# Top-k threshold search, low 16 bits: an eight-maximum shortcut with a conditional full search replaces the unconditional bit search

A Trainium2 kernel in Tile, reviewed for correctness before it was run.

## The reference

~~~python
import math
import jax, jax.numpy as jnp
from jax import lax
import numpy as np
D_MODEL = 1024
BATCH = 1
SEQ = 1024
DEPTH = 2
D_CONV = 512
CONV_WIDTH = 31
N_HEADS = 8
D_HEAD_OUT = 64
D_ATTN = N_HEADS * D_HEAD_OUT
D_MIX = D_CONV + D_ATTN
Q_LORA = 256
KV_LORA = 128
N_IDX_HEADS = 8
D_IDX = 64
TOPK_MAX = 256
N_BUCKETS = 32
MAX_DISTANCE = 128
Q_BLOCK = 128
EPS = 1e-6
SPLIT_SIZES = (D_CONV, D_CONV, D_CONV, Q_LORA, KV_LORA, D_IDX, N_IDX_HEADS, D_ATTN)
D_IN_PROJ = sum(SPLIT_SIZES)
def rmsnorm(x, g):
    xf = x.astype(jnp.float32)
    y = xf * lax.rsqrt(jnp.mean(xf * xf, axis=-1, keepdims=True) + EPS)
    return (y * g.astype(jnp.float32)).astype(x.dtype)
def layernorm(x, g, b):
    xf = x.astype(jnp.float32)
    mu = jnp.mean(xf, axis=-1, keepdims=True)
    var = jnp.mean(jnp.square(xf - mu), axis=-1, keepdims=True)
    y = (xf - mu) * lax.rsqrt(var + EPS)
    return (y * g.astype(jnp.float32) + b.astype(jnp.float32)).astype(x.dtype)
def t5_bucket(n):
    max_exact = N_BUCKETS // 2
    n = jnp.maximum(n, 0)
    nf = jnp.maximum(n, 1).astype(jnp.float32)
    large = max_exact + (jnp.log(nf / max_exact) / math.log(MAX_DISTANCE / max_exact)
                         * (N_BUCKETS - max_exact)).astype(jnp.int32)
    large = jnp.minimum(large, N_BUCKETS - 1)
    return jnp.where(n < max_exact, n, large)
def conformer_conv(u_val, u_gate, conv_w, conv_b, ln_g, ln_b, w_pw2):
    a = u_val * jax.nn.sigmoid(u_gate)
    y = lax.conv_general_dilated(
        a, conv_w[:, None, :].astype(a.dtype), window_strides=(1,),
        padding=[(CONV_WIDTH - 1, 0)], dimension_numbers=("NWC", "WIO", "NWC"),
        feature_group_count=D_CONV) + conv_b
    y = jax.nn.silu(layernorm(y, ln_g, ln_b))
    return y @ w_pw2
def dsa_attention(c_q, c_kv, k_idx, w_idx, q_norm_g, w_uq, w_qidx, kv_norm_g, w_uv, rel_bias):
    B, L, _ = c_q.shape
    k_top = min(TOPK_MAX, L // 4)
    cq = rmsnorm(c_q, q_norm_g)
    q = (cq @ w_uq).reshape(B, L, N_HEADS, KV_LORA)
    q_idx = (cq @ w_qidx).reshape(B, L, N_IDX_HEADS, D_IDX)
    kv = rmsnorm(c_kv, kv_norm_g)
    w = w_idx.astype(jnp.float32) * (N_IDX_HEADS ** -0.5 * D_IDX ** -0.5)
    k_idx_f = k_idx.astype(jnp.float32)
    nb = L // Q_BLOCK
    key_pos = jnp.arange(L)
    def to_blocks(a):
        return a.reshape(B, nb, Q_BLOCK, *a.shape[2:]).swapaxes(0, 1)
    def block_fn(args):
        blk, q_b, qi_b, w_b = args
        t_pos = blk * Q_BLOCK + jnp.arange(Q_BLOCK)
        s_raw = jnp.einsum("bthd,bsd->bths", qi_b.astype(jnp.float32), k_idx_f)
        score = jnp.einsum("bth,bths->bts", w_b, jax.nn.relu(s_raw))
        causal = key_pos[None, :] <= t_pos[:, None]
        score = jnp.where(causal[None], score, -jnp.inf)
        _, sel = lax.top_k(score, k_top)
        kv_sel = jax.vmap(lambda kv_b, i_b: kv_b[i_b])(kv, sel)
        logits = jnp.einsum("bthc,btkc->bthk", q_b, kv_sel).astype(jnp.float32) * (KV_LORA ** -0.5)
        dist = t_pos[None, :, None] - sel
        bias = jnp.moveaxis(rel_bias[t5_bucket(dist)], -1, 2)
        logits = logits + bias.astype(jnp.float32)
        valid = (dist >= 0)[:, :, None, :]
        probs = jax.nn.softmax(jnp.where(valid, logits, -jnp.inf), axis=-1)
        return jnp.einsum("bthk,btkc->bthc", probs.astype(kv.dtype), kv_sel)
    o = lax.map(block_fn, (jnp.arange(nb), to_blocks(q), to_blocks(q_idx), to_blocks(w)))
    o = o.swapaxes(0, 1).reshape(B, L, N_HEADS, KV_LORA)
    o = jnp.einsum("bshc,hcd->bshd", o, w_uv)
    return o.reshape(B, L, D_ATTN)
def first_inputs(seed: int = 0) -> dict:
    key = jax.random.key(seed)
    ks = jax.random.split(key, 24)
    f32 = jnp.float32
    nrm = lambda k, shape, s: jax.random.normal(k, shape, f32) * s
    return {
        "x": nrm(ks[0], (BATCH, SEQ, D_MODEL), 1.0),
        "c": nrm(ks[1], (BATCH, D_MODEL), 1.0),
        "w_ada": nrm(ks[2], (DEPTH, D_MODEL, 3 * D_MODEL), D_MODEL ** -0.5),
        "b_ada": nrm(ks[3], (DEPTH, 3 * D_MODEL), 0.02),
        "g_pre": 1.0 + nrm(ks[4], (DEPTH, D_MODEL), 0.05),
        "w_in": nrm(ks[5], (DEPTH, D_MODEL, D_IN_PROJ), D_MODEL ** -0.5),
        "conv_w": nrm(ks[6], (DEPTH, CONV_WIDTH, D_CONV), CONV_WIDTH ** -0.5),
        "conv_b": nrm(ks[7], (DEPTH, D_CONV), 0.02),
        "conv_ln_g": 1.0 + nrm(ks[8], (DEPTH, D_CONV), 0.05),
        "conv_ln_b": nrm(ks[9], (DEPTH, D_CONV), 0.02),
        "w_pw2": nrm(ks[10], (DEPTH, D_CONV, D_CONV), D_CONV ** -0.5),
        "q_norm_g": 1.0 + nrm(ks[11], (DEPTH, Q_LORA), 0.05),
        "w_uq": nrm(ks[12], (DEPTH, Q_LORA, N_HEADS * KV_LORA), Q_LORA ** -0.5),
        "w_qidx": nrm(ks[13], (DEPTH, Q_LORA, N_IDX_HEADS * D_IDX), Q_LORA ** -0.5),
        "kv_norm_g": 1.0 + nrm(ks[14], (DEPTH, KV_LORA), 0.05),
        "w_uv": nrm(ks[15], (DEPTH, N_HEADS, KV_LORA, D_HEAD_OUT), KV_LORA ** -0.5),
        "rel_bias": nrm(ks[16], (N_BUCKETS, N_HEADS), 0.5),
        "w_out": nrm(ks[17], (DEPTH, D_MIX, D_MODEL), D_MIX ** -0.5),
        "g_post": 1.0 + nrm(ks[18], (DEPTH, D_MODEL), 0.05),
    }
def first_block(x, c, w_ada, b_ada, g_pre, w_in, conv_w, conv_b, conv_ln_g, conv_ln_b, w_pw2,
              q_norm_g, w_uq, w_qidx, kv_norm_g, w_uv, rel_bias, w_out, g_post):
    offsets = [int(v) for v in np.cumsum(SPLIT_SIZES)[:-1]]
    c_act = jax.nn.silu(c)
    for l in range(DEPTH):
        mod = c_act @ w_ada[l] + b_ada[l]
        shift, scale, gate = jnp.split(mod, 3, axis=-1)
        h = rmsnorm(x, g_pre[l]) * (1.0 + scale[:, None, :]) + shift[:, None, :]
        p = h @ w_in[l]
        u_val, u_gate, g_conv, c_q, c_kv, k_idx, w_idx, g_attn = jnp.split(p, offsets, axis=-1)
        y_conv = conformer_conv(u_val, u_gate, conv_w[l], conv_b[l], conv_ln_g[l], conv_ln_b[l],
                                w_pw2[l]) * jax.nn.silu(g_conv)
        y_attn = dsa_attention(c_q, c_kv, k_idx, w_idx, q_norm_g[l], w_uq[l], w_qidx[l],
                               kv_norm_g[l], w_uv[l], rel_bias) * jax.nn.silu(g_attn)
        y = jnp.concatenate([y_conv, y_attn], axis=-1) @ w_out[l]
        x = x + gate[:, None, :] * rmsnorm(y, g_post[l])
    return x
DEPTH_2 = 1
D_RG = D_MODEL
RG_BLOCK_W = 256
RG_BLOCKS = D_RG // RG_BLOCK_W
CONV_W = 4
RG_C = 8.0
HG_EXPAND = 128
HG_HEADS = D_MODEL // HG_EXPAND
HG_DK = HG_EXPAND
HG_DV = D_MODEL // HG_HEADS
HG_CHUNK = 32
F_MIN = 1e-30
D_FF = 4 * D_MODEL
NORM_EPS = 1e-6
SPLIT_SIZES_2 = (D_RG, D_RG, HG_HEADS * HG_DK, HG_HEADS * HG_DK, HG_HEADS * HG_DV, HG_HEADS * HG_DV, D_MODEL, D_MODEL)
D_IN = sum(SPLIT_SIZES_2)
SPLIT_POINTS = tuple(np.cumsum(SPLIT_SIZES_2)[:-1].tolist())
def rms_norm(x, gain):
    xf = x.astype(jnp.float32)
    y = xf * lax.rsqrt(jnp.mean(xf * xf, axis=-1, keepdims=True) + NORM_EPS)
    return (y * gain.astype(jnp.float32)).astype(x.dtype)
def causal_depthwise_conv(x, w, b):
    y = lax.conv_general_dilated(
        x, w[:, None, :].astype(x.dtype), window_strides=(1,),
        padding=((CONV_W - 1, 0),), dimension_numbers=('NWC', 'WIO', 'NWC'),
        feature_group_count=x.shape[-1])
    return y + b.astype(x.dtype)
def rg_lru(x, w_r, b_r, w_i, b_i, lam):
    B_, S_, _ = x.shape
    xf = x.astype(jnp.float32)
    xb = xf.reshape(B_, S_, RG_BLOCKS, RG_BLOCK_W)
    r = jax.nn.sigmoid(jnp.einsum('bsnj,njk->bsnk', xb, w_r.astype(jnp.float32)).reshape(B_, S_, D_RG) + b_r.astype(jnp.float32))
    i = jax.nn.sigmoid(jnp.einsum('bsnj,njk->bsnk', xb, w_i.astype(jnp.float32)).reshape(B_, S_, D_RG) + b_i.astype(jnp.float32))
    log_a = -RG_C * r * jax.nn.softplus(-lam.astype(jnp.float32))
    a = jnp.exp(log_a)
    u = jnp.sqrt(jnp.maximum(-jnp.expm1(2.0 * log_a), 0.0)) * (i * xf)
    def combine(left, right):
        a1, b1 = left
        a2, b2 = right
        return a1 * a2, a2 * b1 + b2
    _, h = lax.associative_scan(combine, (a, u), axis=1)
    return h.astype(x.dtype)
def hgrn2_chunkwise(q, k, log_f, v):
    B_, S_, H, DK = q.shape
    DV = v.shape[-1]
    n_chunks = S_ // HG_CHUNK
    def to_chunks(t):
        return t.reshape(B_, n_chunks, HG_CHUNK, H, t.shape[-1]).transpose(1, 0, 3, 2, 4)
    causal = jnp.tril(jnp.ones((HG_CHUNK, HG_CHUNK), dtype=bool))
    def step(state, chunk):
        qc, kc, lfc, vc = chunk
        cum = jnp.cumsum(lfc, axis=2)
        o_inter = jnp.einsum('bhtk,bhkv->bhtv', qc * jnp.exp(cum), state)
        rel = cum[:, :, :, None, :] - cum[:, :, None, :, :]
        decay = jnp.where(causal[:, :, None], jnp.exp(jnp.minimum(rel, 0.0)), 0.0)
        scores = jnp.einsum('bhtsk,bhsk->bhts', qc[:, :, :, None, :] * decay, kc)
        o_intra = jnp.einsum('bhts,bhsv->bhtv', scores, vc)
        last = cum[:, :, -1, :]
        k_to_end = kc * jnp.exp(jnp.minimum(last[:, :, None, :] - cum, 0.0))
        state = jnp.exp(last)[..., None] * state + jnp.einsum('bhsk,bhsv->bhkv', k_to_end, vc)
        return state, o_inter + o_intra
    state0 = jnp.zeros((B_, H, DK, DV), jnp.float32)
    _, o = lax.scan(step, state0, (to_chunks(q), to_chunks(k), to_chunks(log_f), to_chunks(v)))
    return o.transpose(1, 0, 3, 2, 4).reshape(B_, S_, H, DV)
def hybrid_mixer(h, lower_bound, w_in, conv_w, conv_b, w_r, b_r, w_i, b_i, lam, hg_norm, w_out):
    B_, S_, _ = h.shape
    proj = h @ w_in
    xa, ga, q, f, v, g, m_a, m_b = jnp.split(proj, SPLIT_POINTS, axis=-1)
    xa = causal_depthwise_conv(xa, conv_w, conv_b)
    y_a = rg_lru(xa, w_r, b_r, w_i, b_i, lam) * jax.nn.gelu(ga)
    qf = jax.nn.silu(q.astype(jnp.float32)).reshape(B_, S_, HG_HEADS, HG_DK)
    zf = f.astype(jnp.float32).reshape(B_, S_, HG_HEADS, HG_DK)
    lb = lower_bound.reshape(HG_HEADS, HG_DK)
    sig = jax.nn.sigmoid(zf)
    f_gate = lb + (1.0 - lb) * sig
    log_f = jnp.log(jnp.maximum(f_gate, F_MIN))
    kf = (1.0 - lb) * jax.nn.sigmoid(-zf)
    vf = v.astype(jnp.float32).reshape(B_, S_, HG_HEADS, HG_DV)
    o = rms_norm(hgrn2_chunkwise(qf, kf, log_f, vf), hg_norm)
    y_b = o.reshape(B_, S_, HG_HEADS * HG_DV).astype(h.dtype) * jax.nn.silu(g)
    y = jax.nn.sigmoid(m_a) * y_a + jax.nn.sigmoid(m_b) * y_b
    return y @ w_out
def second_inputs(seed: int = 0) -> dict:
    key = jax.random.key(seed)
    ks = jax.random.split(key, 20)
    f32 = jnp.float32
    nrm = lambda k, shape, scale: jax.random.normal(k, shape, f32) * scale
    a_c = jax.random.uniform(ks[10], (DEPTH_2, D_RG), f32, minval=0.9, maxval=0.999)
    a0 = a_c ** (1.0 / RG_C)
    lam = jnp.log(a0) - jnp.log1p(-a0)
    return {
        'x': jax.random.normal(ks[0], (BATCH, SEQ, D_MODEL), f32),
        'lb_logits': nrm(ks[1], (DEPTH_2, HG_HEADS * HG_DK), 0.1),
        'norm_mix': 1.0 + nrm(ks[2], (DEPTH_2, D_MODEL), 0.02),
        'w_in': nrm(ks[3], (DEPTH_2, D_MODEL, D_IN), D_MODEL ** -0.5),
        'conv_w': nrm(ks[4], (DEPTH_2, CONV_W, D_RG), CONV_W ** -0.5),
        'conv_b': nrm(ks[5], (DEPTH_2, D_RG), 0.02),
        'w_r': nrm(ks[6], (DEPTH_2, RG_BLOCKS, RG_BLOCK_W, RG_BLOCK_W), RG_BLOCK_W ** -0.5),
        'b_r': nrm(ks[7], (DEPTH_2, D_RG), 0.02),
        'w_i': nrm(ks[8], (DEPTH_2, RG_BLOCKS, RG_BLOCK_W, RG_BLOCK_W), RG_BLOCK_W ** -0.5),
        'b_i': nrm(ks[9], (DEPTH_2, D_RG), 0.02),
        'lam': lam,
        'hg_norm': 1.0 + nrm(ks[11], (DEPTH_2, HG_DV), 0.02),
        'w_out': nrm(ks[12], (DEPTH_2, D_MODEL, D_MODEL), D_MODEL ** -0.5),
        'norm_mlp': 1.0 + nrm(ks[13], (DEPTH_2, D_MODEL), 0.02),
        'w_up': nrm(ks[14], (DEPTH_2, D_MODEL, D_FF), D_MODEL ** -0.5),
        'w_down': nrm(ks[15], (DEPTH_2, D_FF, D_MODEL), D_FF ** -0.5),
        'norm_final': 1.0 + nrm(ks[16], (D_MODEL,), 0.02),
    }
def second_block(x, lb_logits, norm_mix, w_in, conv_w, conv_b, w_r, b_r, w_i, b_i, lam, hg_norm, w_out, norm_mlp, w_up, w_down, norm_final):
    sm = jax.nn.softmax(lb_logits.astype(jnp.float32), axis=0)
    lower_bounds = jnp.clip(jnp.cumsum(sm, axis=0) - sm[0], 0.0, 1.0)
    for l in range(DEPTH_2):
        h = rms_norm(x, norm_mix[l])
        x = x + hybrid_mixer(h, lower_bounds[l], w_in[l], conv_w[l], conv_b[l], w_r[l], b_r[l],
                             w_i[l], b_i[l], lam[l], hg_norm[l], w_out[l])
        h = rms_norm(x, norm_mlp[l])
        x = x + jnp.square(jax.nn.relu(h @ w_up[l])) @ w_down[l]
    return rms_norm(x, norm_final)
def setup_inputs(seed=0):
    out = dict(first_inputs(seed))
    for name, value in second_inputs(seed + 1).items():
        if name != "x":
            out[name + "_2"] = value
    return out
def reference(
    x, c, w_ada, b_ada, g_pre, w_in, conv_w, conv_b, conv_ln_g, conv_ln_b, w_pw2, q_norm_g,
    w_uq, w_qidx, kv_norm_g, w_uv, rel_bias, w_out, g_post, lb_logits_2, norm_mix_2, w_in_2,
    conv_w_2, conv_b_2, w_r_2, b_r_2, w_i_2, b_i_2, lam_2, hg_norm_2, w_out_2, norm_mlp_2,
    w_up_2, w_down_2, norm_final_2,
):
    x = first_block(
        x, c, w_ada, b_ada, g_pre, w_in, conv_w, conv_b, conv_ln_g, conv_ln_b, w_pw2, q_norm_g,
        w_uq, w_qidx, kv_norm_g, w_uv, rel_bias, w_out, g_post,
    )
    return second_block(
        x, lb_logits_2, norm_mix_2, w_in_2, conv_w_2, conv_b_2, w_r_2, b_r_2, w_i_2, b_i_2,
        lam_2, hg_norm_2, w_out_2, norm_mlp_2, w_up_2, w_down_2, norm_final_2,
    )
_drawn_inputs = setup_inputs
def setup_inputs(seed=0):
    import zlib
    import numpy as np
    out = dict(_drawn_inputs(seed))
    spreads = {}
    factors = {'conv_b': 2.841,
     'conv_ln_b': 3.891,
     'q_norm_g': 3.692,
     'norm_mix_2': 3.859,
     'b_r_2': 55.567,
     'b_i_2': 28.669,
     'hg_norm_2': 23.253,
     'norm_mlp_2': 12.406,
     'norm_final_2': 7.409,
     'conv_b_2': 5.228}
    for name, (base, spread) in spreads.items():
        noise = np.random.default_rng([zlib.crc32(name.encode()), seed]).standard_normal(out[name].shape)
        drawn = base * np.exp(spread * noise) if base else spread * noise
        out[name] = __import__('jax').numpy.asarray(drawn.astype(out[name].dtype))
    for name, factor in factors.items():
        out[name] = (out[name] * factor).astype(out[name].dtype)
    return out
~~~

## The kernel before

This version passed the check below.

Parts that the change does not touch are left out, as marked.

~~~python
import math
from itertools import chain
from contextlib import ExitStack
import numpy as np
import concourse.bass as bass
import concourse.tile as tile
from concourse import mybir
F32 = mybir.dt.float32
F32R = mybir.dt.float32r
I32 = mybir.dt.int32
U8 = mybir.dt.uint8
BF = mybir.dt.bfloat16
I16 = mybir.dt.int16
U16 = mybir.dt.uint16
AF = mybir.ActivationFunctionType
OP = mybir.AluOpType
PSUM = bass.MemoryType.PSUM
T = 1024
D = 1024
NKT = 8
NTB = 8
DIN = 2504
TAPS = 31
HEADS = 8
TOPK = 256
UNITS = 16
PLAIN = 2
UP_AHEAD = 4
DOWN_AHEAD = 2
EPS = 1e-6
BIG = 1e30
PAGE = 1024
NPAGES = 50
CWORDS = 1500
NOWN = 4
FILL = (2, 2)
AHEAD = ((8, 3), (8, 3))
LAG = (1, 1, 1)
ON_PE = (0, 1)
PRIOR = ((-30, 0, 0, -200, 100, 0, 0, -30, 60, 0, 0, 0, 0), (-30, 0, 0, -200, 100, 0, 0, -30, 60, 0, 0, 0, 0))
LAST = 6
HG_AHEAD = 1
HG_PRIOR = (-100, 0, 0, 0)
HG_ORDER = [(0, (3072, 2048))] + [x for h in range(8) for x in ([(h + 1, (3072, 2048))] if h < 7 else []) + [(h, (5120, 7168))]]
MODS = ([(0, 2)], [(1, 1)], [(1, 0), (1, 2)], [])
RATES = ((1.0, 2.0, 0.2, 3.0, 0.5, 0.2, 0.54, 0.15, 1.2, 0.6, 0.32), (1.0, 2.0, 0.2, 3.0, 0.5, 0.2, 0.54, 0.15, 1.2, 0.6, 0.32))
GATES = ((2, 5, 1), (2, 5, 1))
GROUPS = ((([2], [3, 4]), ([5, 6], [7])), (([2], [3, 4]), ([5, 6], [7])))
def weave(*gens, bg=()):
    runs = [[g, 0, n] for g, n in gens]
    due = [0.0] * len(bg)
    while runs:
        r = min(runs, key=lambda r: r[1] / r[2])
        try:
            next(r[0])
            r[1] += 1
        except StopIteration:
            runs.remove(r)
        for i, (g, rate) in enumerate(bg):
            due[i] += rate
            while due[i] >= 1.0:
                due[i] -= 1.0
                next(g, None)
def cut(ap, *sh):
    if len(sh) == 2:
        return ap.rearrange("p (a b) -> p a b", a=sh[0])
    if len(sh) == 3:
        return ap.rearrange("p (a b c) -> p a b c", a=sh[0], b=sh[1])
    return ap
# ... lines 70 to 72 left out
def prior(tc, g, offset):
    while True:
        with tc.high_priority(offset):
            if next(g, g) is g:
                return
# ... lines 78 to 81 left out
class Stream:
# ... lines 83 to 85 left out
    def fill(self, n):
        while self.srcs and len(self.q) < n:
            self.q.append(self.K.wsplit(self.srcs.pop(0), self.kt, self.n))
    def __next__(self):
# ... lines 90 to 101 left out
class UpWeights:
    def __init__(self, K):
        self.K, self.q, self.gen = K, [], self.run()
    def fill(self, n):
        while len(self.q) < n:
            op = next(self.gen, None)
            if op is None:
# ... lines 109 to 113 left out
    def load(self, g):
        K = self.K
# ... lines 116 to 150 left out
class Kernel:
    def __init__(self, ctx, tc, I, out, dbg=None):
        self.tc, self.nc, self.I, self.out, self.dbg = tc, tc.nc, I, out, dbg or {}
        self.pool = ctx.enter_context(tc.tile_pool(name="pages", bufs=1))
        self.C = self.pool.tile([128, CWORDS], F32, name="consts", tag="consts")
        pp = ctx.enter_context(tc.tile_pool(name="psum", bufs=1, space=PSUM))
        self.P = pp.tile([128, 4096], F32, name="ps")
# ... lines 158 to 164 left out
    def page(self, dt=F32, n=PAGE):
        i = self.free_pages.pop(0)
        self.serial += 1
        t = self.pool.tile([128, n], dt, name=f"pg{i}_{self.serial}", tag=f"pg{i}", bufs=1)
# ... lines 169 to 171 left out
        return ap
    def pages(self, n, dt=F32):
        return [self.page(dt) for _ in range(n)]
    def free(self, *bufs, late=False):
        for b in bufs:
            if isinstance(b, (list, tuple)):
# ... lines 178 to 181 left out
    def settle(self):
        self.free_pages += self.late_pages
        self.late_pages = []
    def const(self, *sh, dt=F32):
        n = int(np.prod(sh))
        off = self.coff
# ... lines 188 to 198 left out
    def dump(self, name, aps):
        if name in self.dbg:
# ... lines 201 to 204 left out
            else:
                self.nc.sync.dma_start(d, aps)
    def split(self, hi, lo, src):
        self.nc.scalar.activation(hi, src, AF.Copy)
        self.nc.vector.tensor_sub(lo, src, hi.bitcast(F32))
# ... lines 210 to 219 left out
    def order(self, later, *first):
        for f in first:
            self.tc.add_manual_dep(later.ins, f.ins.name, mybir.DependencyInfo(
# ... lines 223 to 261 left out
    def setup(self):
# ... lines 263 to 265 left out
        self.dma(sq, I["const_sq"].rearrange("a p b -> p a b"))
        self.ident, self.ones, self.tri = sq[:, 0], sq[:, 1], sq[:, 2]
        idr = self.pool.tile([128, 256], F32R, name="identr", tag="identr")
        self.identr, self.onesr = idr[:, 0:128], idr[:, 128:256]
        nc.scalar.activation(self.identr, self.ident, AF.Copy)
        nc.scalar.activation(self.onesr, self.ones, AF.Copy)
        self.eps = self.const(2)
        nc.vector.memset(self.eps, EPS)
        self.vec = {}
# ... lines 275 to 281 left out
        def flush():
            nonlocal row, slot
            dst = self.const(row)
            ps = self.bank("setup", [6])
            nc.tensor.transpose(ps[:, :row], st[:row, slot * 128:slot * 128 + 128], self.ident[:row, :row])
# ... lines 287 to 295 left out
        def layers(*nms):
            for nm in nms:
                v = self.vec.pop(nm)
                n = v.shape[-1] // 2
                self.vec[nm + "0"], self.vec[nm + "1"] = v[:, :n], v[:, n:]
        rows("c", r1(I["c"][0]), 8)
        both("g_pre", 8)
# ... lines 303 to 305 left out
        c = self.vec["c"]
        th = self.const(8)
        nc.scalar.activation(th, c, AF.Tanh, scale=0.5)
        nc.vector.scalar_tensor_tensor(c, th, 1.0, c, op0=OP.add, op1=OP.mult)
        nc.vector.tensor_scalar(c, c, 0.5, None, op0=OP.mult)
        self.phalf = self.const(2)
        nc.vector.memset(self.phalf, 0.5)
        self.mhalf = self.const(8)
        nc.vector.memset(self.mhalf, -0.5)
        self.ss = [self.const(8) for _ in range(4)]
        self.rs = [self.const(8) for _ in range(4)]
        self.mod = [self.const(24) for _ in range(2)]
        self.gm = [self.const(8) for _ in range(2)]
        def rest():
            both("q_norm_g", 2)
# ... lines 321 to 326 left out
            flush()
            layers("q_norm_g", "kv_norm_g", "conv_ln_g", "conv_ln_b", "conv_b")
            for l in range(2):
                rows(f"conv_w{l}", I["conv_w"][l].rearrange("k (a b) -> (k a) b", b=128), 124)
                flush()
                w = self.vec[f"conv_w{l}"]
                nc.vector.tensor_scalar(w, w, 0.5, None, op0=OP.mult)
                w = self.vec[f"conv_w{l}"] = cut(w, TAPS, 4)
                g = self.vec[f"conv_g{l}"] = [cut(self.const(64), 16, 4) for _ in range(2)]
                even, odd = w[:, 0:31:2], w[:, 1:31:2]
                nc.vector.tensor_sub(g[0][:, :15], odd, even[:, :15])
                nc.vector.tensor_scalar(g[0][:, 15], even[:, 15], -1.0, None, op0=OP.mult)
                nc.vector.tensor_sub(g[1][:, 1:], odd, even[:, 1:])
                nc.vector.tensor_scalar(g[1][:, 0], even[:, 0], -1.0, None, op0=OP.mult)
            for nm, n in (("conv_b", 8), ("b_r", 8), ("b_i", 8), ("lam", 8), ("hg_norm", 1), ("lb_logits", 8)):
                rows(nm + "_2", r1(I[nm + "_2"][0]), n)
            rows("conv_w_2", I["conv_w_2"][0].rearrange("k (a b) -> (k a) b", b=128), 32)
            flush()
            self.free(st)
            self.vec["conv_w_2"] = cut(self.vec["conv_w_2"], 4, 8)
            self.widx = self.const(8, 8)
            self.tk = {nm: self.const(8) for nm in ("cnt", "tm", "cand", "hi", "k2", "g", "r", "half", "hn", "neg")}
            self.tki = {nm: self.const(8, dt=I32) for nm in ("xor", "hi", "lo")}
            self.mx = [self.const(2) for _ in range(4)]
            self.sums = [self.const(2) for _ in range(4)]
            self.x1 = [self.tc.dram_tile([T, D], F32, name=f"x{i}") for i in range(2)]
            self.toep = self.tc.dram_tile([HEADS, 128, 384], F32, name="toep")
            self.gate = self.tc.dram_tile([1024, T], F32, name="gate")
            self.hidden = self.tc.dram_tile([7, UNITS, 128, 512], F32, name="hidden")
        self.setup_rest = rest
    def bias_table(self):
        nc, I = self.nc, self.I
        pg = self.page()
        rb, oh, neg = pg[:32, 0:8], pg[:32, 8:392], pg[:8, 392:776]
        self.dma(rb, I["rel_bias"])
        self.dma(oh, I["const_bucket"])
        ps = self.bank("setup", [7])
        nc.tensor.matmul(ps[:8, :384], lhsT=rb, rhs=oh, start=True, stop=True)
        nc.vector.tensor_scalar(neg, ps[:8, :384], -1.0, None, op0=OP.mult)
        self.dma(self.toep, neg.rearrange("h (o c) -> h o c", o=1).to_broadcast([8, 128, 384]))
        self.free(pg)
    def g_mod(self, l, parts, banks, own):
        nc = self.nc
        w = self.I["w_ada"][l]
        c = self.vec["c"]
        for p in parts:
# ... lines 373 to 382 left out
            for k in range(8):
                nc.tensor.matmul(ps[:, k:k + 1], lhsT=acc[:, k * 128:k * 128 + 128], rhs=self.ones[:, 0:1], start=True,
                                 stop=True)
            m = self.mod[l][:, p * 8:p * 8 + 8]
            nc.vector.tensor_add(m, ps[:, 0:8], self.vec[f"b_ada{l}"][:, p * 8:p * 8 + 8])
# ... lines 388 to 390 left out
    def norm_tiles(self, xs, gm, sh, hT, tb0, banks):
        nc = self.nc
        hi, lo = hT
        m = len(xs)
        kk = 4 // m
        ss = self.ring("ss", self.ss)
        rs = self.ring("rs", self.rs)
        xn = self.pages(m)
        for i, x in enumerate(xs):
            nc.scalar.activation(xn[i], x, AF.Square, accum_out=ss[:, i:i + 1])
        self.rstd_col(rs[:, :m], ss[:, :m], D)
        for i, x in enumerate(xs):
            nc.vector.tensor_scalar(xn[i], x, rs[:, i:i + 1], None, op0=OP.mult)
        cols = slice(tb0 * 128, (tb0 + m) * 128)
        for k in range(0, 8, kk):
            ps = cut(self.bank("normps", banks), kk, m * 128)
            for a in range(kk):
                for i in range(m):
                    nc.tensor.transpose(ps[:, a, i * 128:(i + 1) * 128], xn[i][:, (k + a) * 128:(k + a + 1) * 128],
                                        self.ident)
            t = self.page()
            tf = cut(t[:, :512], kk, m * 128)
            for a in range(kk):
                g = gm[:, k + a:k + a + 1]
                if sh is None:
                    nc.scalar.activation(tf[:, a], ps[:, a], AF.Copy, scale=g)
                else:
                    nc.scalar.activation(tf[:, a], ps[:, a], AF.Identity, scale=g, bias=sh[:, k + a:k + a + 1])
                self.split(hi[k + a][:, cols], lo[k + a][:, cols], tf[:, a])
            self.free(t)
        self.free(xn)
    def first(self, x, ws):
        nc = self.nc
        NB, NC = 3, 4
        w, c = self.I["w_ada"][0], self.vec["c"]
        def load(q):
            pg = self.pages(4)
            for i in range(4):
                for r in range(2):
                    k = 2 * i + r
                    self.dma(cut(pg[i][:, r * 512:r * 512 + 512], 2, 256),
                             w[k * 128:(k + 1) * 128, 0:2048].rearrange("p (a n) -> p a n", a=2)[:, :, q * 256:q * 256 + 256])
            return pg
# ... lines 434 to 540 left out
    def layer(self, l, ws, hT, x_src, x_dst, nxt, extra, after, pre):
# ... lines 542 to 547 left out
        A, Y, YA = [], [], []
# ... lines 549 to 640 left out
        def g_latents():
            kv, kx = self.page(), self.page()
            KI = self.pages(2, F32R)
# ... lines 644 to 693 left out
        def views(base, n):
            c = [(0, n)] if n <= 512 else [(0, n // 2), (n // 2, n)]
            ps = cut(base, 2, 512)[:, :len(c), :c[0][1]]
            return c, ps, (lambda ap: cut(ap, len(c), c[0][1]))
        SC = {}
        def g_scores(wq, c):
            wqh, wql = wq
            cqh, cql = lat["cq"]
            KI = lat["KI"]
            rls = self.pages(2)
            qis = self.page(F32R)
            for h in range(8):
# ... lines 706 to 713 left out
                for i in range(3):
                    b = 3 * c + 2 + i
                    n = n_of[b]
                    cs, ps, ct = views(self.bank("l", lp, 2), n)
                    lh = q[:, i * 128:i * 128 + 128]
                    for p in range(2):
                        for i, (a, e) in enumerate(cs):
                            nc.tensor.matmul(ps[:, i], lhsT=lh, rhs=KI[p][:, a:e], start=p == 0, stop=p == 1)
                    rl = self.ring("rl", rls)[:, :n]
# ... lines 723 to 728 left out
                    if h == 7:
                        d = SC[b][:, n - 128:]
                        nc.gpsimd.affine_select(out=d, in_=d, pattern=[[-1, 128]], compare_op=OP.is_ge, fill=-3.0e38,
                                                base=0, channel_multiplier=1)
                    yield
# ... lines 734 to 736 left out
        def g_topk(dve, act):
            tk, ti = self.tk, self.tki
            bs = dve + act
            nb, nd, na = slice(min(bs), max(bs) + 1), slice(dve[0], dve[-1] + 1), slice(act[0], act[-1] + 1)
            cnt_pg = self.page(F32)
            junk = [cnt_pg[:, :512].bitcast(BF), cnt_pg[:, 512:].bitcast(BF)]
            tot = sum(n_of[b] for b in bs)
            kps = self.pages(-(-tot // 1024), F32)
            room = {}
            for b in sorted(bs, reverse=True):
                need = n_of[b] // 2
                i = next(i for i in range(len(kps)) if sum(r for q, o, r in room.values() if q == i) + need <= 512)
                off = sum(r for q, o, r in room.values() if q == i)
                room[b] = (i, off, need)
            KH = {b: kps[i][:, o:o + r].bitcast(I16) for b, (i, o, r) in room.items()}
            KL = {b: kps[i][:, 512 + o:512 + o + r].bitcast(U16) for b, (i, o, r) in room.items()}
            halves_of = lambda b: SC[b].bitcast(U16).rearrange("p (n u) -> p n u", u=2)
            col = lambda t, b: t[:, b:b + 1]
            junk_a = lambda b: junk[1][:, :n_of[b]]
            junk_d = lambda b: junk[0][:, :n_of[b]]
            for b in bs:
                nc.scalar.activation(junk_a(b), halves_of(b)[:, :, 1].bitcast(I16), AF.Sign, bias=self.phalf[:, 0:1],
                                     accum_out=col(tk["cnt"], b))
                nc.vector.tensor_scalar(col(tk["neg"], b), col(tk["cnt"], b), float(2 * TOPK - n_of[b]), None,
                                        op0=OP.is_lt)
            neg = tk["neg"][:, nb]
            nc.vector.tensor_scalar(ti["xor"][:, nb], neg, 65535.0, None, op0=OP.mult)
            nc.vector.tensor_scalar(ti["hi"][:, nb], neg, 32767.0, None, op0=OP.mult)
            if dve:
                nc.vector.tensor_scalar(tk["cand"][:, nd], tk["neg"][:, nd], -32768.0, 16384.0, op0=OP.mult, op1=OP.add)
            nc.vector.tensor_scalar(tk["half"][:, na], tk["neg"][:, na], -32768.0, 16383.5, op0=OP.mult, op1=OP.add)
            for b in bs[::-1]:
                nc.vector.tensor_scalar(KH[b].bitcast(U16), halves_of(b)[:, :, 1],
                                        ti["hi"].bitcast(U16)[:, 2 * b:2 * b + 1], None, op0=OP.bitwise_xor)
            yield
            def stage(keys, top, limits):
                for bit in range(top, -1, -1):
                    step, nxt = float(1 << bit), float((1 << bit) >> 1)
                    for b in act:
                        nc.scalar.activation(junk_a(b), keys[b], AF.Sign, scale=-1.0, bias=col(tk["half"], b),
                                             accum_out=col(tk["cnt"], b))
                        lim = col(tk["k2"], b) if limits else float(n_of[b] - 2 * TOPK)
                        nc.gpsimd.tensor_scalar(col(tk["hn"], b), col(tk["half"], b), nxt, None, op0=OP.add)
                        nc.gpsimd.tensor_scalar(col(tk["tm"], b), col(tk["cnt"], b), lim, -step, op0=OP.is_gt,
                                                op1=OP.mult)
                        nc.gpsimd.tensor_tensor(col(tk["half"], b), col(tk["tm"], b), col(tk["hn"], b), op=OP.add)
                    for b in dve:
                        nc.vector.tensor_scalar(junk_d(b), keys[b], col(tk["cand"], b), None, op0=OP.is_ge, op1=OP.add,
                                                accum_out=col(tk["cnt"], b))
                    if dve:
                        if limits:
                            for b in dve:
                                nc.vector.tensor_scalar(col(tk["tm"], b), col(tk["cnt"], b), col(tk["k2"], b), -step,
                                                        op0=OP.is_lt, op1=OP.mult)
                        else:
                            nc.vector.tensor_scalar(tk["tm"][:, nd], tk["cnt"][:, nd], float(TOPK), -step, op0=OP.is_lt,
                                                    op1=OP.mult)
                        nc.vector.scalar_tensor_tensor(tk["cand"][:, nd], tk["tm"][:, nd], nxt, tk["cand"][:, nd],
                                                       op0=OP.add, op1=OP.add)
                    yield
                nc.vector.tensor_scalar(tk["cand"][:, na], tk["half"][:, na], 0.5, None, op0=OP.add)
            yield from stage(KH, 14, False)
            nc.vector.tensor_copy(tk["hi"][:, nb], tk["cand"][:, nb])
            nc.vector.tensor_scalar(tk["half"][:, nb], tk["cand"][:, nb], -1.0, -0.5, op0=OP.mult, op1=OP.add)
            for b in bs[::-1]:
                nc.vector.tensor_scalar(KL[b], halves_of(b)[:, :, 0], ti["xor"].bitcast(U16)[:, 2 * b:2 * b + 1], None,
                                        op0=OP.bitwise_xor)
                nc.scalar.activation(junk_a(b), KH[b], AF.Sign, bias=col(tk["half"], b), accum_out=col(tk["g"], b))
                nc.vector.scalar_tensor_tensor(KL[b], KH[b], col(tk["hi"], b), KL[b], op0=OP.is_equal, op1=OP.mult)
                if b in dve:
                    nc.vector.tensor_scalar(col(tk["k2"], b), col(tk["g"], b), -0.5, float(TOPK) - 0.5 * n_of[b],
                                            op0=OP.mult, op1=OP.add)
                else:
                    nc.vector.tensor_scalar(col(tk["k2"], b), col(tk["g"], b), 2.0 * n_of[b] - 2 * TOPK, None,
                                            op0=OP.add)
            nc.vector.memset(tk["cand"][:, nb], 32768.0)
            nc.vector.memset(tk["half"][:, nb], 32767.5)
            yield
            yield from stage(KL, 15, True)
            nc.vector.tensor_scalar(tk["half"][:, nb], tk["cand"][:, nb], -1.0, -0.5, op0=OP.mult, op1=OP.add)
            nc.vector.tensor_copy(ti["lo"][:, nb], tk["cand"][:, nb])
            nc.vector.tensor_tensor(ti["lo"][:, nb], ti["lo"][:, nb], ti["xor"][:, nb], op=OP.bitwise_xor)
            nc.vector.tensor_copy(ti["xor"][:, nb], tk["hi"][:, nb])
            nc.vector.tensor_tensor(ti["hi"][:, nb], ti["xor"][:, nb], ti["hi"][:, nb], op=OP.bitwise_xor)
            nc.vector.scalar_tensor_tensor(ti["hi"][:, nb], ti["hi"][:, nb], 16, ti["lo"][:, nb],
                                           op0=OP.logical_shift_left, op1=OP.bitwise_or)
            for b in bs:
                nc.scalar.activation(junk_a(b), KL[b], AF.Sign, bias=col(tk["half"], b), accum_out=col(tk["r"], b))
                nc.vector.tensor_add(col(tk["r"], b), col(tk["r"], b), col(tk["g"], b))
                nc.vector.tensor_scalar(col(tk["r"], b), col(tk["r"], b), -0.5, float(TOPK - n_of[b]), op0=OP.mult,
                                        op1=OP.add)
            yield
            csp = kps[0]
            for b in bs:
                x, eq, cs = SC[b], junk_d(b), csp[:, :n_of[b]]
                th = col(ti["hi"].bitcast(F32), b)
                nc.vector.tensor_scalar(eq, x, th, None, op0=OP.is_equal)
                nc.vector.tensor_tensor_scan(cs, self.ones[:, 0:1].to_broadcast([128, n_of[b]]), eq, 0.0, op0=OP.mult,
                                             op1=OP.add)
                nc.vector.tensor_scalar(x, x, th, BIG, op0=OP.is_le, op1=OP.mult)
                nc.vector.scalar_tensor_tensor(eq, cs, col(tk["r"], b), eq, op0=OP.is_le, op1=OP.mult)
                nc.vector.scalar_tensor_tensor(x, eq, -BIG, x, op0=OP.mult, op1=OP.add)
                yield
            self.free(cnt_pg, kps, late=True)
        def norm_keys():
            kv = lat["kv"]
# ... lines 843 to 853 left out
        def split_keys():
            kv = lat["kv"]
            V = self.pages(4)
            kvh, kvl = self.pages(2, F32R)
            t, wuv = self.pages(2)
            self.dma(cut(wuv[:, :512], 8, 64), I["w_uv"][l].rearrange("h c d -> c h d"))
            for s in halves:
                nc.scalar.activation(t[:, s], kv[:, s], AF.Copy, scale=-128.0 ** -0.5)
                self.split(kvh[:, s], kvl[:, s], t[:, s])
            for b in range(8):
                ps = self.bank("t", s4)
                nc.tensor.matmul(ps, lhsT=kv[:, b * 128:b * 128 + 128], rhs=wuv[:, :512], start=True, stop=True)
                nc.scalar.activation(V[b // 2][:, b % 2 * 512:b % 2 * 512 + 512], ps, AF.Copy)
            self.free(kv, t, wuv)
            return kvh, kvl, V
        pr = lambda g, i: prior(self.tc, g, PRIOR[l][i]) if PRIOR[l][i] else g
        conv = pr(g_conv(), 0)
        gates = pr(g_gates(), 1)
        early, mid, late = extra
        more = early()
        weave((pr(g_inputs(), 11), 8), bg=[(more, RATES[l][8]), (conv, RATES[l][0])])
        drain(more)
        wq = idx_weights()
        weave((pr(g_latents(), 9), 6), bg=[(conv, RATES[l][1])])
        if l == 0:
            self.bias_table()
        sp = self.pages(2)
        SC.update({4: sp[0][:, :640], 2: sp[0][:, 640:], 3: sp[1][:, :512]})
        top1, top2 = (pr(g_topk(*g), 2 + i) for i, g in enumerate(GROUPS[l]))
        g1, g2, g3_ = GATES[l]
        weave((pr(g_scores(wq, 0), 4), 24), (part(gates, g1), g1), bg=[(conv, RATES[l][2])])
        sp += self.pages(3)
        SC.update({7: sp[2], 6: sp[3][:, :896], 5: sp[4][:, :768]})
        weave((pr(g_scores(wq, 1), 4), 24), (part(gates, g2), g2), bg=[(top1, RATES[l][3]), (conv, RATES[l][10])])
        for b in range(2, 8):
            self.dump(f"score{l}_{b}", SC[b])
        norm_keys()
        keys = split_keys()
        weave((gates, g3_), (top1, 37), bg=[(conv, RATES[l][10]), (top2, RATES[l][5])])
        self.free(hT)
        wu = []
# ... lines 895 to 919 left out
        PT, GP = self.pages(2)
# ... lines 921 to 940 left out
        def g_attn(blocks, both):
            for b in blocks:
                n = n_of[b]
                q = slice(b * 128, b * 128 + 128)
                near = min(256, n)
                gb = cut(GP[:, b % 2 * 512:b % 2 * 512 + 512], 4, 128)
                self.dma(gb, self.gate[0:512, q].rearrange("(h p) t -> p h t", p=128))
                if b % 2 == 0:
                    YA.append(self.page())
                yb = cut(YA[b // 2][:, b % 2 * 512:b % 2 * 512 + 512], 4, 128)
                for hp in range(4):
                    Ps = []
                    mx = self.ring("mx", self.mx)
                    sm = self.ring("sums", self.sums)
                    for h in (2 * hp, 2 * hp + 1):
# ... lines 956 to 958 left out
                        qhh, qlh = (z[b // 4][h // 2][:, q] for z in (qh, ql))
                        for i, (a, e) in enumerate(cs):
                            nc.tensor.matmul(ps[:, i], lhsT=qlh, rhs=kvh[:, a:e], start=True, stop=False)
                            if i == len(cs) - 1:
                                pn = ps[:, i, wd - near:wd]
                                tn = slice((h % 4 + 1) * 256 - near, (h % 4 + 1) * 256)
                                for tt in (T2l, T2h):
                                    nc.tensor.matmul(pn, lhsT=self.identr, rhs=tt[h // 4][:, tn], start=False,
                                                     stop=False)
                            nc.tensor.matmul(ps[:, i], lhsT=qhh, rhs=kvl[:, a:e], start=False, stop=False)
                            nc.tensor.matmul(ps[:, i], lhsT=qhh, rhs=kvh[:, a:e], start=False, stop=True)
                        pg = self.page()
                        P = pg[:, :n]
                        Ps.append(pg)
                        m1, s1 = mx[:, h % 2:h % 2 + 1], sm[:, h % 2:h % 2 + 1]
                        if b >= 2:
                            nc.vector.tensor_tensor_reduce(out=ct(P), in0=ps, in1=ct(SC[b]), scale=1.0, scalar=3.0e38,
                                                           op0=OP.add, op1=OP.min, accum_out=m1)
                        else:
                            pf = ps[:, 0]
                            nc.vector.tensor_tensor(P[:, n - 128:], pf[:, n - 128:], self.tri, op=OP.add)
                            if b == 1:
                                nc.vector.tensor_copy(P[:, :128], pf[:, :128])
                            nc.vector.tensor_reduce(m1, P, axis=mybir.AxisListType.X, op=OP.min)
                        nc.scalar.activation(P, P, AF.Exp, scale=-1.0, bias=m1, accum_out=s1)
                        yield
                    nc.vector.reciprocal(sm, sm)
                    pu = self.bank("pu", [6])
                    uv, rb = pu[:, :128], pu[:, 128:256]
                    for hi in range(2):
                        nc.tensor.matmul(rb[hi * 64:hi * 64 + 64], lhsT=sm[:, hi:hi + 1].to_broadcast([128, 64]),
                                         rhs=self.ident, start=True, stop=True)
                    nc.vector.tensor_mul(gb[:, hp], gb[:, hp], rb)
                    for j0 in range(0, b + 1, 2):
                        js = [j for j in (j0, j0 + 1) if j <= b]
                        pt = self.bank("pt", [4, 5])
                        for jj, j in enumerate(js):
                            for hi in range(2):
                                c = jj * 256 + hi * 128
                                nc.tensor.transpose(pt[:, c:c + 128], Ps[hi][:, j * 128:j * 128 + 128], self.ident)
                        wdt = len(js) * 256
                        th = self.ring("PT", [PT[:, :512], PT[:, 512:]])
                        if both and j0 % 4 == 0:
                            nc.vector.tensor_copy(th[:, :wdt], pt[:, :wdt])
                        else:
                            nc.scalar.activation(th[:, :wdt], pt[:, :wdt], AF.Copy)
                        for jj, j in enumerate(js):
                            for hi in range(2):
                                v = j % 2 * 512 + (2 * hp + hi) * 64
                                nc.tensor.matmul(uv[hi * 64:hi * 64 + 64], lhsT=V[j // 2][:, v:v + 64],
                                                 rhs=th[:, jj * 256 + hi * 128:jj * 256 + hi * 128 + 128], start=j == 0,
                                                 stop=j == b)
                    self.free(Ps)
                    nc.vector.tensor_mul(yb[:, hp], uv, gb[:, hp])
                    yield
                if b == 3:
                    self.free(qh[0], ql[0])
        weave((pr(g_attn(range(5), False), 5), 60), (top2, 29), bg=[(conv, RATES[l][7])])
        for b in range(2, 8):
            self.dump(f"sel{l}_{b}", SC[b])
        self.settle()
        bg, more = chain(conv, pr(g_norm_conv(), 7), pr(g_pw2(), 8)), pr(mid(), 12)
        weave((pr(g_attn(range(5, 8), True), 6), 36), bg=[(bg, RATES[l][6]), (more, RATES[l][9])])
        drain(bg)
        drain(more)
        self.settle()
        self.free(sp, qh[1], ql[1], kvh, kvl, V, T2h, T2l, PT, GP)
        wo = [self.wsplit(I["w_out"][l][k * 128:(k + 1) * 128], 1, 1024) for k in range(8)]
        gg, gp = self.page(), self.page()
        src = I["g_post"][l]
        self.dma(gp, bass.AP(tensor=src.tensor, offset=src.offset, ap=[[0, 128], [1, 1024]]))
        for q in range(2):
            ps = self.bank("t", [4, 5])
            for i in range(4):
                k = q * 4 + i
                nc.tensor.matmul(ps[:, i * 128:(i + 1) * 128],
                                 lhsT=self.mod[l][:, 16 + k:17 + k].to_broadcast([128, 128]), rhs=self.ident, start=True,
                                 stop=True)
            nc.vector.tensor_mul(gg[:, q * 512:(q + 1) * 512], ps, gp[:, q * 512:(q + 1) * 512])
        self.free(gp)
# ... lines 1039 to 1041 left out
        for tb in range(8):
# ... lines 1043 to 1051 left out
            ss, rs = self.ring("ss", self.ss), self.ring("rs", self.rs)
            nc.scalar.activation(x, ps, AF.Square, accum_out=ss[:, 0:1])
            self.rstd_col(rs[:, 0:1], ss[:, 0:1], D)
            nc.vector.scalar_tensor_tensor(x, ps, rs[:, 0:1], gg, op0=OP.mult, op1=OP.mult)
# ... lines 1056 to 1059 left out
            if tb or LAG[l] == 0:
                self.hand_on(nxt, pend)
        self.free(gg, [w[2] for w in wo])
        while pend:
            self.hand_on(nxt, pend)
    def hand_on(self, nxt, pend):
        tb, x = pend.pop(0)
        nxt(tb, [x])
        self.free(x)
    def eighth(self, Y, YA, tb):
        yh, yl = self.page(F32R), self.page(F32R)
        c = slice(tb * 128, tb * 128 + 128)
        for k, y in enumerate(Y):
            m = slice(k * 128, k * 128 + 128)
            self.split(yh[:, m], yl[:, m], y[:, c])
# ... lines 1075 to 1087 left out
    def softplus_neg_lam(self):
        nc = self.nc
        lam = self.vec["lam_2"]
        e, z, z2, p = (self.const(8) for _ in range(4))
        nc.scalar.activation(z, lam, AF.Abs)
        nc.scalar.activation(e, z, AF.Exp, scale=-1.0)
# ... lines 1094 to 1122 left out
    def mixer(self, ws, hT, x_src, x_dst, after):
# ... lines 1124 to 1127 left out
        Y = []
        def g_rg(n):
            XC = self.pages(2)
            YR = [None, None]
            XR = (self.pages(2, F32R), self.pages(2, F32R))
# ... lines 1133 to 1169 left out
            RI = [self.pages(2), self.pages(2)]
# ... lines 1171 to 1179 left out
            TT = self.pages(2)
# ... lines 1181 to 1206 left out
        MK = cut(misc[:, 0:224].bitcast(U8), 7, 128)
        d0p = misc[:, 256:768].bitcast(BF)
        ST = [misc[:, 768 + i * 128:896 + i * 128] for i in range(2)]
        EL = [self.const(8) for _ in range(2)]
# ... lines 1211 to 1227 left out
        PB = self.pages(2)
# ... lines 1229 to 1242 left out
        S = {}
        def g_proj(h):
            F, Q = self.pages(2)
# ... lines 1246 to 1248 left out
        def prepare(h):
            F, Q = S[h]["F"], S[h]["Q"]
# ... lines 1251 to 1265 left out
            CUM = self.page()
# ... lines 1267 to 1269 left out
            QH = self.page()
# ... lines 1271 to 1287 left out
        def g_levels(h):
            K, Q, CUM = (S[h][n] for n in ("K", "Q", "CUM"))
            P = S[h]["P"] = self.ring("PB", PB)
# ... lines 1291 to 1325 left out
            for li in range(7):
                m = 64 >> li
                W = self.page()
                c4, k4, q4 = ct(CUM, m), ct(K, m), ct(Q, m)
                if li < 6:
# ... lines 1331 to 1337 left out
                    L, R = W, W
                else:
# ... lines 1340 to 1345 left out
                    L, R = K, Q
# ... lines 1347 to 1352 left out
        def g_out(h, VB):
            QH, KT, P, el = (S[h][n] for n in ("QH", "KT", "P", "el"))
            o = h % 2 * 128
            OB = self.page()
            prev = None
            for q, s in enumerate(halves):
                po = self.bank("t", [4, 5])
                for i in range(4):
# ... lines 1361 to 1363 left out
                    V = VB[c // 4][:, c % 4 * 256 + o:c % 4 * 256 + o + 128]
# ... lines 1365 to 1410 left out
        VB = self.pages(2)
# ... lines 1412 to 1414 left out
        for h in range(8):
# ... lines 1416 to 1422 left out
            if h % 2 == 1 and h < 7:
                VN = self.pages(2)
                weave((pr(g_out(h, VB), 2), 5), (pr(g_v(h // 2 + 1, VN), 3), 8))
                self.free(VB)
                VB = VN
# ... lines 1428 to 1434 left out
        hm = []
        def nxt(tb, xs):
            if not hm:
                hm.extend((self.pages(8, F32R), self.pages(8, F32R)))
# ... lines 1439 to 1461 left out
    def mlp(self, ws, hm, x_src):
# ... lines 1463 to 1465 left out
        B = {(k, n): ([hm[0][4 * k + i][:, halves[n]] for i in range(4)], [hm[1][4 * k + i][:, halves[n]] for i in range(4)])
             for k in range(2) for n in range(2)}
        def prod(op, act, ps, first=True, last=True):
            _, wh, wl = op
            for k in range(4):
# ... lines 1471 to 1499 left out
        def sums():
            T = {i: (self.pages(2, F32R), self.pages(2, F32R)) for i in (1, 2, 3)}
# ... lines 1502 to 1519 left out
        def unit(g):
            t = self.pages(2)
            u = self.pages(2)
            p1, u2, u3, u4 = (half(t[i // 2], i % 2) for i in range(4))
            def step(act):
                op = ws.take()
                ps = bank()
# ... lines 1527 to 1556 left out
        W = {}
# ... lines 1558 to 1561 left out
        PROD = {1: (0, Q11, None), 2: (1, Q21, None), 5: (3, Q11, (Q12, Q11)), 6: (4, Q11, (Q22, Q11)),
                7: (5, Q12, (Q22, Q12)), 3: (6, Q22, None), 4: (2, Q11, (Q11, Q21))}
        NEED = {1: Q11, 2: Q21, 5: Q12, 6: Q22}
        DONE = {7: Q12, 3: Q22}
# ... lines 1566 to 1642 left out
        X = {}
# ... lines 1644 to 1693 left out
def build(ctx, tc, I, out, dbg=None, stop=None):
    K = Kernel(ctx, tc, I, out, dbg)
# ... lines 1696 to 1709 left out
    EXTRA = [[(lambda m=m: mod(*m)) for m in MODS[:3]], [lambda: mod(*MODS[3]), none, none]]
    srcs = [x, K.x1[0], K.x1[1]]
    for l in range(2):
        gm, sh = (K.gm[1], K.mod[1][:, 0:8]) if l == 0 else (K.vec["norm_mix_2"], None)
        nh = []
        def nxt(tb, xs):
            if not nh:
                nh.extend((K.pages(8, F32R), K.pages(8, F32R)))
# ... lines 1718 to 1754 left out
_OUT = ((1, 1024, 1024), "float32")
def kernel(**inputs):
# ... lines 1757 to 1762 left out
    for name, a in given.items():
        arrays[f"in_{name}_dram"] = a
        aps[name] = nc.dram_tensor(f"in_{name}_dram", a.shape, mybir.dt.from_np(a.dtype), kind="ExternalInput").ap()
    out = nc.dram_tensor("out_0_dram", _OUT[0], mybir.dt.from_np(np.dtype(_OUT[1])), kind="ExternalOutput").ap()
# ... lines 1767 to 1772 left out
~~~

## The change

The second half of the top-256 search ran 16 counting passes over the low key halves of query blocks 2 to 7. After the high half is fixed, few keys usually share it, so the remaining rank `k2` is small. The new code takes the eight largest low halves per row with one vector instruction and picks the `k2`-th by comparing against a table of ranks. A flag summed over all partitions guards the old bit search, which now runs only if some row has a rank above eight.

~~~diff
--- before.py
+++ after.py
@@ -22,17 +22,19 @@
 DIN = 2504
 TAPS = 31
 HEADS = 8
 TOPK = 256
+FLAG_LAG = 2
+TOP2_LEFT = 22
 UNITS = 16
 PLAIN = 2
 UP_AHEAD = 4
 DOWN_AHEAD = 2
 EPS = 1e-6
 BIG = 1e30
 PAGE = 1024
 NPAGES = 50
-CWORDS = 1500
+CWORDS = 1520
 NOWN = 4
 FILL = (2, 2)
 AHEAD = ((8, 3), (8, 3))
 LAG = (1, 1, 1)
@@ -344,10 +346,13 @@
             flush()
             self.free(st)
             self.vec["conv_w_2"] = cut(self.vec["conv_w_2"], 4, 8)
             self.widx = self.const(8, 8)
-            self.tk = {nm: self.const(8) for nm in ("cnt", "tm", "cand", "hi", "k2", "g", "r", "half", "hn", "neg")}
-            self.tki = {nm: self.const(8, dt=I32) for nm in ("xor", "hi", "lo")}
+            self.tk = {nm: self.const(8) for nm in ("cnt", "tm", "cand", "hi", "k2", "g", "r", "half", "hn", "neg", "flag")}
+            self.tki = {nm: self.const(8, dt=I32) for nm in ("xor", "hi", "lo", "flag")}
+            self.rank8 = self.const(8)
+            for i in range(8):
+                nc.vector.memset(self.rank8[:, i:i + 1], i + 1.0)
             self.mx = [self.const(2) for _ in range(4)]
             self.sums = [self.const(2) for _ in range(4)]
             self.x1 = [self.tc.dram_tile([T, D], F32, name=f"x{i}") for i in range(2)]
             self.toep = self.tc.dram_tile([HEADS, 128, 384], F32, name="toep")
@@ -768,52 +773,70 @@
             for b in bs[::-1]:
                 nc.vector.tensor_scalar(KH[b].bitcast(U16), halves_of(b)[:, :, 1],
                                         ti["hi"].bitcast(U16)[:, 2 * b:2 * b + 1], None, op0=OP.bitwise_xor)
             yield
-            def stage(keys, top, limits):
+            def stage(keys, top):
                 for bit in range(top, -1, -1):
                     step, nxt = float(1 << bit), float((1 << bit) >> 1)
                     for b in act:
                         nc.scalar.activation(junk_a(b), keys[b], AF.Sign, scale=-1.0, bias=col(tk["half"], b),
                                              accum_out=col(tk["cnt"], b))
-                        lim = col(tk["k2"], b) if limits else float(n_of[b] - 2 * TOPK)
+                        lim = float(n_of[b] - 2 * TOPK)
                         nc.gpsimd.tensor_scalar(col(tk["hn"], b), col(tk["half"], b), nxt, None, op0=OP.add)
                         nc.gpsimd.tensor_scalar(col(tk["tm"], b), col(tk["cnt"], b), lim, -step, op0=OP.is_gt,
                                                 op1=OP.mult)
                         nc.gpsimd.tensor_tensor(col(tk["half"], b), col(tk["tm"], b), col(tk["hn"], b), op=OP.add)
                     for b in dve:
                         nc.vector.tensor_scalar(junk_d(b), keys[b], col(tk["cand"], b), None, op0=OP.is_ge, op1=OP.add,
                                                 accum_out=col(tk["cnt"], b))
                     if dve:
-                        if limits:
-                            for b in dve:
-                                nc.vector.tensor_scalar(col(tk["tm"], b), col(tk["cnt"], b), col(tk["k2"], b), -step,
-                                                        op0=OP.is_lt, op1=OP.mult)
-                        else:
-                            nc.vector.tensor_scalar(tk["tm"][:, nd], tk["cnt"][:, nd], float(TOPK), -step, op0=OP.is_lt,
-                                                    op1=OP.mult)
+                        nc.vector.tensor_scalar(tk["tm"][:, nd], tk["cnt"][:, nd], float(TOPK), -step, op0=OP.is_lt,
+                                                op1=OP.mult)
                         nc.vector.scalar_tensor_tensor(tk["cand"][:, nd], tk["tm"][:, nd], nxt, tk["cand"][:, nd],
                                                        op0=OP.add, op1=OP.add)
                     yield
                 nc.vector.tensor_scalar(tk["cand"][:, na], tk["half"][:, na], 0.5, None, op0=OP.add)
-            yield from stage(KH, 14, False)
+            yield from stage(KH, 14)
             nc.vector.tensor_copy(tk["hi"][:, nb], tk["cand"][:, nb])
             nc.vector.tensor_scalar(tk["half"][:, nb], tk["cand"][:, nb], -1.0, -0.5, op0=OP.mult, op1=OP.add)
             for b in bs[::-1]:
                 nc.vector.tensor_scalar(KL[b], halves_of(b)[:, :, 0], ti["xor"].bitcast(U16)[:, 2 * b:2 * b + 1], None,
                                         op0=OP.bitwise_xor)
                 nc.scalar.activation(junk_a(b), KH[b], AF.Sign, bias=col(tk["half"], b), accum_out=col(tk["g"], b))
                 nc.vector.scalar_tensor_tensor(KL[b], KH[b], col(tk["hi"], b), KL[b], op0=OP.is_equal, op1=OP.mult)
-                if b in dve:
-                    nc.vector.tensor_scalar(col(tk["k2"], b), col(tk["g"], b), -0.5, float(TOPK) - 0.5 * n_of[b],
-                                            op0=OP.mult, op1=OP.add)
-                else:
-                    nc.vector.tensor_scalar(col(tk["k2"], b), col(tk["g"], b), 2.0 * n_of[b] - 2 * TOPK, None,
-                                            op0=OP.add)
-            nc.vector.memset(tk["cand"][:, nb], 32768.0)
-            nc.vector.memset(tk["half"][:, nb], 32767.5)
+                nc.vector.tensor_scalar(col(tk["k2"], b), col(tk["g"], b), -0.5, float(TOPK) - 0.5 * n_of[b],
+                                        op0=OP.mult, op1=OP.add)
             yield
-            yield from stage(KL, 15, True)
+            n3 = len(bs)
+            m8, e8 = (cut(cnt_pg[:, 448 + i * 32:448 + i * 32 + n3 * 8], n3, 8) for i in range(2))
+            k2 = tk["k2"][:, nb]
+            flag = tk["flag"][:, bs[0]:bs[0] + 1]
+            nc.vector.tensor_scalar(tk["tm"][:, nb], k2, 8.5, None, op0=OP.is_ge, op1=OP.add, accum_out=flag)
+            for i, b in enumerate(sorted(bs)):
+                nc.vector.max(out=m8[:, i], in_=KL[b])
+                yield
+            for _ in range(FLAG_LAG):
+                yield
+            ps = self.bank("t", s4)
+            nc.tensor.matmul(ps[0:1, 0:1], lhsT=flag, rhs=self.ones[:, 0:1], start=True, stop=True)
+            more = ti["flag"][0:1, bs[0]:bs[0] + 1]
+            nc.vector.tensor_copy(more, ps[0:1, 0:1])
+            nc.vector.tensor_tensor(e8, self.rank8.rearrange("p (a b) -> p a b", a=1).to_broadcast([128, n3, 8]),
+                                    k2.rearrange("p (a b) -> p a b", b=1).to_broadcast([128, n3, 8]), op=OP.is_equal)
+            nc.vector.tensor_mul(e8, e8, m8)
+            nc.vector.tensor_reduce(tk["cand"][:, nb], e8, axis=mybir.AxisListType.X, op=OP.add)
+            yield
+            with self.tc.If(nc.vector.value_load(more, min_val=0, max_val=384) > 0):
+                nc.vector.memset(tk["cand"][:, nb], 32768.0)
+                for bit in range(15, -1, -1):
+                    step, nxt = float(1 << bit), float((1 << bit) >> 1)
+                    for b in bs:
+                        nc.vector.tensor_scalar(junk_d(b), KL[b], col(tk["cand"], b), None, op0=OP.is_ge, op1=OP.add,
+                                                accum_out=col(tk["cnt"], b))
+                    nc.vector.tensor_tensor(tk["tm"][:, nb], tk["cnt"][:, nb], k2, op=OP.is_lt)
+                    nc.vector.tensor_scalar(tk["tm"][:, nb], tk["tm"][:, nb], -step, nxt, op0=OP.mult, op1=OP.add)
+                    nc.vector.tensor_add(tk["cand"][:, nb], tk["tm"][:, nb], tk["cand"][:, nb])
+            yield
             nc.vector.tensor_scalar(tk["half"][:, nb], tk["cand"][:, nb], -1.0, -0.5, op0=OP.mult, op1=OP.add)
             nc.vector.tensor_copy(ti["lo"][:, nb], tk["cand"][:, nb])
             nc.vector.tensor_tensor(ti["lo"][:, nb], ti["lo"][:, nb], ti["xor"][:, nb], op=OP.bitwise_xor)
             nc.vector.tensor_copy(ti["xor"][:, nb], tk["hi"][:, nb])
@@ -1012,9 +1035,9 @@
                     nc.vector.tensor_mul(yb[:, hp], uv, gb[:, hp])
                     yield
                 if b == 3:
                     self.free(qh[0], ql[0])
-        weave((pr(g_attn(range(5), False), 5), 60), (top2, 29), bg=[(conv, RATES[l][7])])
+        weave((pr(g_attn(range(5), False), 5), 60), (top2, TOP2_LEFT), bg=[(conv, RATES[l][7])])
         for b in range(2, 8):
             self.dump(f"sel{l}_{b}", SC[b])
         self.settle()
         bg, more = chain(conv, pr(g_norm_conv(), 7), pr(g_pw2(), 8)), pr(mid(), 12)
~~~

## The check

The check is the build for the chip, then a run in the instruction-level simulator with its race detector on. The run must end, and the outputs must be finite and agree with the reference within bounds. The ways it can end:

A. it passes
B. a data race: two accesses to the same memory (SBUF, PSUM or DRAM) that nothing orders, a PSUM bank conflict among them
C. a semaphore race: a wait that different increments can meet, or an increment or clear that is not ordered with a wait and can change what the wait sees
D. deadlock or hang: instructions wait on each other for ever, whether the build finds the cycle, the simulator stops, or the run times out
E. NaN or inf turns up in an output or on the way
F. wrong values: finite, but they differ from the reference by more than the check allows
G. a read of memory that was never written or still holds another tile's data, or an access out of bounds
H. the build refuses the kernel: no space, an operand or instruction that the hardware rules do not allow, or a check of the builder such as low-precision accumulation
I. the chip stops the program with an error

## The review, before the run

**Selection arithmetic.** `g` is 2·(keys above `hi`) − n, so `k2 = -0.5*g + 256 - 0.5*n` is the integer rank left over. It is at least 1, and is now computed the same way for every block. `KL` is zero outside the bucket, which holds at least `k2` members. The `k2`-th largest of `KL` is therefore what the old search converged to, value 0 included. `rank8` holds 1..8, so `e8 * m8` summed over the inner axis picks exactly that element, and integers below 65536 are exact in fp32. A row with `k2` above 8 gets 0 here, but it also raises the flag.

**Fallback arithmetic.** `cand` starts at 32768. Each trip adds `-step` if `cnt < k2`, plus `nxt`, and `nxt` is 0 at bit 0. This is the old recurrence, now run for all three blocks on the vector engine. It rewrites every column of `nb`, so a mixture of rows is handled.

**Scratch overlap.** `m8` occupies words 448..471 of `cnt_pg` and `e8` words 480..503. In the high stage `junk_d` reaches at most n=896 in bf16, which is words 0..447. `junk_a` starts at word 512. `junk_d(7)` covers words 0..511 and does overlap, but only in the fallback and the tie pass. Both come after `tensor_reduce` has consumed `e8`; same-tile tracking orders those writes.

**Flag path.** `accum_out=flag` gives 0..3 per partition. The matmul against `self.ones[:, 0:1]` sums to at most 384, matching `max_val=384`. The vector copy from PSUM converts to int32 in `more`. Flag columns 2 and 5 keep the two groups apart. Every producer and consumer is a tracked access, and the load is on the engine that wrote `more`.

**PSUM.** `self.bank("t", s4)` is the rotation `split_keys` already uses with `conv` suspended. The Trainium skill's PSUM page says a starting matmul clears written bits for the bank in the quadrants it touches, so an accumulation left open across a yield would be damaged. In the visible attention code no `yield` lies between the `pu` or `pt` allocation and its read. `conv` and `gates` are not shown, so this is not fully closed.

**Shapes and dtypes.** `rank8` broadcasts to [128,3,8] with a zero middle step, and `k2` with a zero inner step. The reduction gives [128,3]. `max` reads uint16 and writes eight fp32 values; the skill's VectorE page gives fp32 internal compute with integers converted, which keeps 16-bit keys exact. All of `m8` is written before it is read. Blocks have at least 384 keys.

**Space.** Two flag arrays and `rank8` need 24 words, while `CWORDS` grows by 20, so at least four spare words must have existed. Visible allocations come to about 1010 words, plus 384 if the three 128-wide squares live there. That is about 1394, leaving room for hidden columns. In SBUF, 50 pages (204800 bytes), 6080 bytes of constants and 1024 for `identr` make 211904. The skill's SBUF page gives about 208 KiB usable, or 212992 bytes.

**Control flow.** The `If` body has no `yield`, so no other generator's instructions land inside it. It holds vector instructions only, allocates no tile, and its condition is a vector-engine register. The producing matmul precedes the branch in program order, so no cycle between PE and vector is visible. Skipped increments are left to the scheduler.

**Pacing.** A group now yields 1+15+1+3+2+1+1+1+3 = 28 times. The 37 passed for `top1` and `TOP2_LEFT` only set weave rates; `weave` runs each listed generator until it stops.

The least trusted place is `with self.tc.If(nc.vector.value_load(...) > 0)`: a single-engine condition inside a large reordered schedule with manual dependency edges. The constant budget comes second.

Chances: A 68%, B 4%, C 3%, D 6%, E 1%, F 4%, G 2%, H 11%, I 1%.

Forecast: A.

## The result

The version passed the check. It also gave the right result on a Trainium2 chip.

## Why

**What the evidence is.** The build, simulator, race detector, comparison and a chip run all passed. No run with a part left out is shown. The reasons below come from the code, and the pass agrees with them.

**The rank.** The shortcut needs `k2` as a plain count in every block. The change removes the old `else` branch and uses `-0.5*g + 256 - 0.5*n` throughout. With `g = 2c - n`, where `c` keys lie above `hi`, this gives `256 - c`, an integer of at least 1.

Had the old form `g + 2n - 512` stayed for block 7 (n = 1024), it would give `2c + 512`. The flag would always rise, and the fallback would then compare counts with the wrong limit.

**The selection.** `KL` is zero outside the bucket, and the bucket holds at least `k2` members. `rank8` holds 1 to 8 and the flag uses `is_ge` 8.5, so every integer rank is either matched by `is_equal` or raises the flag. A threshold of 9.5 would let rank 9 through with a candidate of 0. The step also needs `nc.vector.max` to return values in descending order with repeats kept, as the matching output suggests.

**The fallback.** It starts again at `memset(tk["cand"][:, nb], 32768.0)` and rewrites all three columns. Rows the shortcut had already solved are solved again, not mixed. Without that memset, the search would start from the shortcut's values.

**Scratch.** `m8` is words 448 to 471 of `cnt_pg`, and `e8` is 480 to 503. In the high stage the vector blocks reach n = 896, which is words 0 to 447, and `junk_a` starts at 512. `junk_d(7)` covers 0 to 511, but first appears after `tensor_reduce` has consumed `e8`. In the second group, reading `e8` again after the fallback had run would have broken this.

**The flag.** `accum_out=flag`, the matmul, `tensor_copy(more, ...)` and `value_load(more, ...)` form one chain of tracked accesses. Three blocks times 128 partitions give at most 384, the stated `max_val`. Columns 2 and 5 separate the two groups.

**The conditional.** The body holds no `yield`. Generators run interleaved, so a `yield` inside would let `weave` trace another generator's instructions within the `If`, and they would be skipped with it. Both lines that read the resulting `cand`, from `tk["half"]` on, come after the block.

**Names.** `more` and `nxt` also exist in `layer`. Both are assigned inside `g_topk`, so they are local there, and the outer `nxt` and `more` keep their values. A `nonlocal` would have damaged them.

**PSUM.** The flag matmul uses `start=True` on one output row. The Trainium skill's PSUM page says such a matmul clears written bits over the whole bank in that quadrant. In the attention code shown, the `uv` sums run from first to last matmul with no `yield`. The banks of `gates` are in lines left out, and the pass indicates no damage there.

**Space.** The new constants take 24 words and `CWORDS` grows by 20. The build and run passed, which fits at least four spare words before.

**Not settled.** Nothing shows whether any row had `k2` above 8, so the fallback body may not have executed; a run that forces it is not run. Nor is it shown whether equal low halves occurred among the eight largest.

## On a chip

The chip run is reported as right, so what stays open is other data: a row set that takes the other side of the `If` may not have been executed on either the simulator or the chip. On silicon the ordering of consecutive vector instructions also matters, since the Trainium skill's VectorE page reports stale same-engine reads where no semaphore stands between writer and reader. The first point rests on the code and the reported result, the second on that page.

## The review in hindsight

The forecast was right. The deciding step was the selection arithmetic: `k2` "is now computed the same way for every block", together with the fallback that "rewrites every column of `nb`". The scratch-word count, closed by the order of `tensor_reduce` before the fallback, and the remark that the `If` body has no `yield` dealt with two further risks. The two places the review trusted least, the `If` condition and the constant budget, were closed by the build and the run, not by the review.

Some gaps remain. "picks exactly that element" assumes that `nc.vector.max` sorts downward and keeps repeats; this was not stated as an assumption. The reuse of `more` and `nxt`, both live names in `layer`, was not examined, although Python scoping closes it at once. "Skipped increments are left to the scheduler" is a reliance on the tool, not a check. The review also did not say that one data set may exercise only one side of the branch, which limits what any pass can show.

## What to carry to other kernels

When a common-case shortcut with a guarded fallback replaces a full search, check that the shortcut's range and the guard's threshold meet without a gap, and that the fallback rebuilds every value it shares with the shortcut. Check that shared quantities are in one unit for all blocks, as `k2` had to become a count here. In generator-woven code, make sure no `yield` sits inside a conditional block. A pass on one data set does not show that both sides of the branch ran.
